# A change to a kernel

A Trainium2 kernel in raw Bass. Each change is traced through the code before it is run; then its result is given, and at the end why.

## The inputs

From the reference program:

~~~python
D_MODEL = 1024
BATCH = 1
SEQ = 256
DEPTH = 1
MEM_LEN = 256
EPS = 1e-6
D_FF = 2816
FFN_RES_WEIGHT = 0.5
CONV_A_WIDTH = D_MODEL
CONV_A_K = 3
SSM_D_INNER = 2 * D_MODEL
SSM_HEAD_DIM = 64
SSM_HEADS = SSM_D_INNER // SSM_HEAD_DIM
SSM_GROUPS = 4
SSM_STATE = 128
SSM_CONV_K = 4
SSM_CHUNK = 128
SSM_CONV_CH = SSM_D_INNER + 2 * SSM_GROUPS * SSM_STATE
XATTN_HEADS = 4
XATTN_HEAD_DIM = D_MODEL // XATTN_HEADS
XATTN_SCALE = 1.0 / math.sqrt(XATTN_HEAD_DIM)
IN_SIZES = (CONV_A_WIDTH, CONV_A_WIDTH, CONV_A_WIDTH,
            SSM_D_INNER, SSM_CONV_CH, SSM_HEADS,
            D_MODEL, D_MODEL)
D_IN_PROJ = sum(IN_SIZES)
IN_SPLITS = tuple(int(v) for v in np.cumsum(IN_SIZES)[:-1])
DEPTH_2 = 2
N_A_LAYERS = DEPTH_2 // 2
N_B_LAYERS = DEPTH_2 - N_A_LAYERS
GDN_HEADS = 6
GDN_DK = 128
GDN_DV = 128
GDN_QK_W = GDN_HEADS * GDN_DK
GDN_V_W = GDN_HEADS * GDN_DV
CONV_K = 4
CHUNK = 64
SWA_HEADS = 12
SWA_KV_HEADS = 2
SWA_DH = 64
SWA_GROUP = SWA_HEADS // SWA_KV_HEADS
def setup_inputs(seed=0):
    out = dict(first_inputs(seed))
    for name, value in second_inputs(seed + 1).items():
        if name != "x":
            out[name + "_2"] = value
    return out
def setup_inputs(seed=0):
    import zlib
    import numpy as np
    out = dict(_drawn_inputs(seed))
    spreads = {}
    factors = {'ffn1_norm': 3.738,
     'ssm_conv_b': 3.065,
     'ssm_d': 6.445,
     'ssm_norm': 4.315,
     'xattn_norm': 8.0,
     'mem_norm': 8.0,
     'ffn2_norm': 6.115,
     'ln_mix_2': 3.074,
     'ln_ffn_2': 2.882,
     'ln_mem_2': 8.0,
     'gdn_norm_2': 5.333,
     'swa_sinks_2': 43.401,
     'ln_kv_2': 8.0}
    for name, (base, spread) in spreads.items():
        noise = np.random.default_rng([zlib.crc32(name.encode()), seed]).standard_normal(out[name].shape)
        drawn = base * np.exp(spread * noise) if base else spread * noise
        out[name] = jnp.asarray(drawn.astype(out[name].dtype))
    for name, factor in factors.items():
        out[name] = (out[name] * factor).astype(out[name].dtype)
    return out
~~~

## The kernel

This version passes the check below. Parts that the changes do not touch are left out, as marked.

~~~python
from contextlib import ExitStack
import numpy as np
import concourse.bass as bass
from concourse import mybir
F32 = mybir.dt.float32
F32R = mybir.dt.float32r
I32 = mybir.dt.int32
ALU = mybir.AluOpType
ACT = mybir.ActivationFunctionType
AX = mybir.AxisListType
P = 128
S = 256
# ... lines 13 to 33 left out
ORDER = [
# ... lines 35 to 39 left out
    ("mem2k", 2, "row"), ("mem2v", 2, "pair"), ("ba", 1, "row"), ("qkv", 9, "row"),
# ... lines 41 to 45 left out
KIND = {name: kind for name, _, kind in ORDER}
# ... lines 47 to 71 left out
HEADS = {"xatt": ["x"] * 4, "matt0": ["m"] * 4, "att2": ["m"] * 4 + ["s"] * 12}
PER = {"xatt": 1, "matt0": 2, "att2": 2}
HEAD0 = {"xatt": 0, "matt0": 4, "att2": 8}
OUT0 = {"xatt": 0, "matt0": 4, "att2": 6}
ATT2 = [("R", 0), ("R", 1), ("T", 0), ("T", 1), ("T", 2), ("R", 2), ("O", 0), ("T", 3), ("T", 4), ("O", 1), ("T", 5), ("T", 6),
        ("R", 3), ("O", 2), ("T", 7), ("T", 8), ("O", 3), ("T", 9), ("T", 10), ("O", 4), ("T", 11), ("T", 12), ("O", 5),
        ("T", 13), ("T", 14), ("O", 6), ("T", 15), ("O", 7)]
# ... lines 79 to 85 stand in the diff
U0 = {}
_u = 0
# ... lines 88 to 93 stand in the diff
_p = 0
for _name, _n in [(g, 8) for g in GAINS] + [
        ("conv_a", 24), ("ssm_conv", 96), ("ssm_conv_b", 24), ("ssm_d", 16), ("ssm_norm", 16),
        ("dt_bias", 1), ("a_log", 1), ("gdn_conv", 72), ("gdn_norm", 1), ("gdn_dt_bias", 1),
        ("gdn_a_log", 1), ("sinks", 12), ("inv_freq", 1), ("eps", 1)]:
    PC[_name] = _p
# ... lines 100 to 108 left out
for _i, _name in enumerate(NORM):
    STAT[_name] = _i + 1
TURN = {n: i for i, n in enumerate([n for n in NORM if n != "final"])}
SPL = {n: i for i, n in enumerate(["ffn0", "mix", "xattn", "ffn1", "mix_a", "ffn2", "kv", "mix_b", "ffn3"])}
# ... lines 113 to 117 left out
XN = {n: i for i, n in enumerate(["mix", "xattn", "mix_a", "kv", "out"])}
def build(nc, x_in, mem_in, mem2_in, pos_in, w_in, par_in, ident_in, ones_in, tri_in, lvl_in, rope_in,
          band_in, out):
    ctx = ExitStack()
    with ctx:
        at = [(nc.sbuf_base + 31) // 32 * 32]
        names = [0]
        def place(name, shape, dt, kb):
            names[0] += 1
            return nc.alloc_sbuf_tensor_at(f"{name}_{names[0]}", shape, dt, offset=at[0] + int(kb * 1024))
# ... lines 128 to 133 left out
        HB = 88
        h_hi = place("h_hi", [P, FT, S], F32R, HB)
        h_lo = place("h_lo", [P, FT, S], F32R, HB + 22)
        WB = HB + 44
        CB = WB + 68
        ident = place("ident", [P, P], F32, CB)
        ones = place("ones", [P, P], F32, CB + 0.5)
        tri = place("tri", [P, 384], F32, CB + 1)
# ... lines 142 to 169 left out
        x_dt = place("x_dt", [P, 4, 2, 512], F32, HB)
        cbm = place("cbm", [P, 4, 384], F32, HB + 16)
        bc = [place("bc", [P, 4, S], F32, WB + 16 + 4 * i) for i in range(2)]
        dec = [place("dec", [P, 4, 384], F32, kb_) for kb_ in (HB + 38, WB + 56, WB + 62)]
# ... lines 174 to 183 left out
        qkv = place("qkv", [P, 18, S], F32, WB)
# ... lines 185 to 188 left out
        lt = place("lt", [P, 6, 384], F32, WB + 38)
        a_t = place("a_t", [P, 6, 384], F32, WB + 47)
        kb = place("kb", [P, 6, S], F32, HB + 12)
        l2sq = [place("l2sq", [P, 2, S], F32, WB + 20 + 2 * i) for i in range(4)]
        grow = [place("grow", [P, S], F32, HB + i) for i in range(7)]
        lrow = place("lrow", [P, S], F32, HB + 8)
        brow = place("brow", [P, S], F32, HB + 9)
        pick = place("pick", [P, 6, P], F32, HB + 18)
        ones_at = place("ones_at", [P, 76], F32, CB + 7.3125)
        ostat = place("ostat", [P, 3, 12], F32, CB + 7.625)
        iX = place("iX", [P, GS, P], F32, HB)
        iY = place("iY", [P, GS, P], F32, HB + 6)
        iQ = place("iQ", [P, GS, P], F32, HB + 12)
        iE = [place("iE", [P, GS, P], F32, HB + 18 + 6 * i) for i in range(2)]
        gdec = place("gdec", [P, 6, 384], F32, HB + 24)
        lvl = place("lvl", [P, 7, P], F32, HB + 33)
        vb = place("vb", [P, 2, 6, P], F32, HB + 37)
        vn = [place("vn", [P, 6, P], F32, HB + 18 + 3 * i) for i in range(2)]
        r1 = place("r1", [P, 6, P], F32, HB + 12)
        og = place("og", [P, 4, 3, P], F32, HB)
        osq = [place("osq", [P, 3, P], F32, HB + 15 + 1.5 * i) for i in range(2)]
        kz = place("kz", [P, 2, 2, S], F32, HB + 8)
        vz = place("vz", [P, 2, 2, 2, P], F32, HB + 12)
        mkz = place("mkz", [P, 4, S], F32, HB + 16)
        mvz = place("mvz", [P, 2, 4, P], F32, HB + 30)
# ... lines 214 to 223 left out
        bank = [ctx.enter_context(nc.psum_tensor(f"bank{i}", [P, 2, S], F32)) for i in range(8)]
# ... lines 225 to 235 left out
        unit_done, unit_free = sem("unit_done"), sem("unit_free")
        s0_done, acc_part, x_up, x_turned, x_in_done = sem("s0_done"), sem("acc_part"), sem("x_up"), sem("x_turned"), sem("x_in_done")
        n_sq, n_sd, n_rs, n_xn, n_t, n_hi, n_lo = [sem(f"norm_{s}") for s in ("sq", "sd", "rs", "xn", "t", "hi", "lo")]
        m_sq, m_sum, m_sd, m_rs, m_t, mem_hi, mem_lo = [sem(f"mem_{s}") for s in ("sq", "sum", "sd", "rs", "t", "hi", "lo")]
        for s in ("loaded_x0", "loaded_x1", "loaded_par", "loaded_const", "loaded_mem", "loaded_mem2", "loaded_lvl", "loaded_pos", "loaded_band",
                  "ffn_act", "ffn_t", "ffn_hi", "ffn_lo", "short_act", "short_cv", "conv_tap", "conv_first", "conv_act", "short_hi",
# ... lines 242 to 248 stand in the diff
        W = sems
        def bank_of(u):
            return bank[5 + u % 3]
        def done(stage, n=None):
            return P0[stage] + 2 * (NUM[stage] if n is None else n)
        def x_at(name, s):
            change = NORM[name][0]
            k = UPDATES.index(change)
            return 4 * k + (4 if s else 3 if KIND.get(change) == "proj" else 2)
        def stat_of(name, what):
            o = 6 * (STAT[name] % 2) + 2 * ("sum", "root", "rstd").index(what)
# ... lines 260 to 276 left out
        def att2_unit(what, i):
            return U0["att2"] + ATT2.index((what, i))
# ... lines 279 to 281 left out
        ROW_STEPS = ["alog", "abs", "exp", "one", "ln", "den", "rec", "ratio", "log1p", "tiny", "sum", "dt", "la", "ones", "scan"]
        GDN_STEPS = ["zero", "bias"] + ROW_STEPS + ["bexp", "bone", "brec"]
        def chain(eng, s, steps, name, make):
            i = steps.index(name)
# ... lines 286 to 288 left out
        def unit_of(stage, what, i):
            n = att_seq(len(HEADS[stage]), PER[stage]).index((what, i))
# ... lines 291 to 302 left out
        def flat(b):
            return b[:].rearrange("p a c -> p (a c)")
        def quads(b, n=4):
            return b[:].rearrange("p a (k c) -> p (a k) c", k=2)[:, 0:n, :]
# ... lines 307 to 310 left out
        def _(sp):
            for q, (c, h) in enumerate(PIECES):
# ... lines 313 to 321 left out
        @block.gpsimd
        def _(pool):
            def lows(a, n):
                for q in range(a, n):
                    pool.wait_ge(hi_made, q + 1)
# ... lines 327 to 332 stand in the diff
                for c in range(2):
                    nc.gpsimd.tensor_tensor(iE[i % 2][:, 6 * c:6 * c + 6, :], lt[:, :, 256 * c:256 * c + P],
                                            lvl[:, i:i + 1, :].to_broadcast([P, 6, P]), ALU.mult).then_inc(W["lev_p"], 1)
            level(1)
            for li, lev in enumerate(LEVELS[:-1]):
                if li < 4:
                    lows(P0["wo0"] + li, P0["wo0"] + li + 1)
                pool.wait_ge(unit_done, U0[f"inv{lev}"] + 3)
                level(li + 2)
            lows(P0["wo0"] + 4, NPIECE)
        @block.tensor
        def _(pe):
            mm = nc.tensor.matmul
            def row_stage(name, hi, lo, ready=None, tiles=2, sub=None, halves=(0, 1)):
                j0, n = sub or (0, NUM[name])
                for j in range(j0, j0 + n):
# ... lines 349 to 351 left out
                    elif G0[name] + j > 3:
                        pe.wait_ge(row_free, G0[name] + j - 3)
                    for h in halves:
                        q = P0[name] + 2 * j + h
                        pe.wait_ge(split_done, q + 1)
                        for t in range(tiles):
                            for k in range(4):
                                if ready and j == j0 and t == 0:
                                    ready(4 * h + k)
                                a = slice(k * S + t * P, k * S + t * P + P)
# ... lines 362 to 497 left out
            def start_unit(u):
                if u >= 3:
                    pe.wait_ge(unit_free, u - 2)
                return bank_of(u)
# ... lines 502 to 534 left out
            def attention(stage, q_of, k_of, v_of, probs, pt):
                heads, per, h0 = HEADS[stage], PER[stage], HEAD0[stage]
                def scores(i):
                    b = bank[i % 4]
                    if i >= 4:
                        pe.wait_ge(W["at_exp"], h0 + i - 3)
                    kind = heads[i]
# ... lines 542 to 554 left out
                for what, i in att_seq(len(heads), per):
                    b = start_unit(unit_of(stage, what, i))
                    if what == "T":
                        pe.wait_ge(W["at_p"], h0 + i + 1)
# ... lines 559 to 587 left out
            def x_turn(i):
                pe.wait_ge(W["conv_act"], 2 * i + 2)
# ... lines 590 to 635 left out
            pe.wait_ge(W["conv_act"], 12)
# ... lines 637 to 690 left out
            def gain_and_mem2():
                for n in range(2):
                    b = start_unit(U0["gfin"] + n)
                    pe.wait_ge(W["gain_diag"], 1)
                    for k in range(4):
                        m = mm(quads(b)[:, k, :], ones[:], gdiag[:, 4 * n + k, :], start=k == 0, stop=k == 3, skip_group_check=True)
                    m.then_inc(unit_done, 1)
                mem_sum(1, sq_main, bank[NB])
                pe.wait_ge(unit_free, U0["bacols"])
# ... lines 700 to 707 left out
            pe.wait_ge(W["picks"], 2)
            for j in range(9):
                row_stage("qkv", u_hi, u_lo, sub=(j, 1))
                if 2 <= j < 8:
                    n = j - 2
                    pe.wait_ge(W["gl_sq"], n + 1)
                    for t in range(2):
                        r = 2 * n + t + (26 if n >= 3 else 0)
                        m = mm(bank[NB][0:38, 0, :], ones_at[:, 37 - r:75 - r], l2sq[n % 4][:, t, :], start=r == 0, stop=r == 37)
                    m.then_inc(W["gl_sum"], 1)
# ... lines 718 to 724 stand in the diff
            pe.wait_ge(W["g_step"], len(GDN_STEPS))
            for c in range(2):
                m = nc.tensor.transpose(b[:, 0, 64 * c:64 * c + 38], grow[6][0:38, c * P:c * P + P], ident[0:38, 0:38])
            m.then_inc(unit_done, 1)
            pe.wait_ge(W["picks"], 3)
            spread("gc", 0, grow[6])
            spread("gc", 1, grow[6])
            row_stage("mq0", u_hi, u_lo, halves=(0,))
            pe.wait_ge(W["gl_rs"], 2)
            spread("gc", 2, grow[6])
            spread("kb", 0, brow)
            row_stage("mq0", u_hi, u_lo, halves=(1,))
            spread("kb", 1, brow)
            spread("kb", 2, brow)
            spread("kn", 0, lrow)
            def gate(j, h):
                g = G0["gz"] + j
                if h == 0:
                    pe.wait_ge(row_free, g - 3)
                nat_piece("gz", j, h, bank[g % 4 if j < 2 else NB], u_hi, u_lo)
# ... lines 745 to 778 stand in the diff
            pe.wait_ge(row_free, G0["gz"] + 2)
            for li, lev in enumerate(LEVELS):
                last = li == len(LEVELS) - 1
                for n in range(3):
                    b = start_unit(U0[f"inv{lev}"] + n)
                    pe.wait_ge(unit_free, U0[f"inv{lev}"] + n - 2)
                    pe.wait_ge(W["lev_p"], 2 * li + 2)
# ... lines 786 to 795 stand in the diff
                        if not last:
                            mm(b[:, s // 2, o], iY[:, 4 * n + s, :], iQ[:, 4 * n + s, :], start=True, stop=True)
# ... lines 798 to 803 stand in the diff
                    bb = b[:].rearrange("p a (k c) -> p (a k) c", k=2)
                    for h in range(3):
                        m = fn(bb[:, h, :], 3 * n + h)
                    m.then_inc(unit_done, 1)
            memory = attention("matt0", lambda i: [mq[64 * (i % 2):64 * (i % 2) + 64, i // 2, :]],
                               lambda i: [mk[0][64 * (i % 2):64 * (i % 2) + 64, i // 2, :]],
                               lambda i, mc, t: mv[0][:, mc, i * 64:i * 64 + 64], pr_m, pt_s)
            next(memory)
            six("v0", lambda o, h: mm(o, iY[:, h, :], vb[:, 0, h, :], start=True, stop=True))
            gate(2, 0)
            next(memory)
            pe.wait_ge(unit_free, U0["v0"] + 2)
            six("lv", lambda o, h: mm(o, lt[:, h, P:S], vn[0][:, h, :], start=True, stop=True))
            gate(2, 1)
            next(memory)
            pe.wait_ge(unit_free, U0["lv"] + 2)
            six("v1", lambda o, h: mm(o, iY[:, 6 + h, :], r1[:, h, :], start=True, stop=True))
# ... lines 821 to 823 left out
            for n in range(4):
                b = start_unit(U0["o"] + n)
                c, g = n // 2, n % 2
                for t in range(3):
                    h = 3 * g + t
                    m = mm(quads(b)[:, t, :], a_t[:, h, c * P:c * P + P], vn[0][:, h, :], start=True, stop=c == 0)
                    if c:
                        m = mm(quads(b)[:, t, :], a_t[:, h, S:384], vn[1][:, h, :], start=False, stop=True)
# ... lines 832 to 837 left out
            for n in range(4):
# ... lines 839 to 842 left out
                for t in range(3):
                    m = nc.tensor.transpose(quads(b)[:, t, :], og[:, n, t, :], ident[:])
# ... lines 845 to 893 left out
            def heads_out(o):
                b = start_unit(att2_unit("O", o))
                pe.wait_ge(unit_free, att2_unit("T", 2 * o + 1) + 1)
                for t in range(2):
                    h = 2 * o + t
                    for mc in range(2):
                        p0 = P if h >= 4 and mc else 0
# ... lines 901 to 960 left out
        def _(act):
# ... lines 962 to 1020 left out
            def ffn(f, early, before_down=None):
                name, norm = f"ffn{f}_up", f"ffn{f}"
                def gate(j, s):
                    r = 2 * j + s
                    if s:
                        act.wait_ge(piece_done, done(name, 2 * j + 2))
                    else:
                        act.wait_ge(s0_done, S0[name] + j + 1)
                    if j >= 2:
                        act.wait_ge(row_free, G0[name] + 2 * (j - 2) + s + 1)
                    fn(act_g[j % 2][:, s, :], bank[FB[r % 3]][:, 0, :], ACT.Silu,
                       scale=stat_of(norm, "rstd")[:, s:s + 1]).then_inc(W["ffn_act"], 1)
# ... lines 1033 to 1050 left out
            def attention(stage, scale, probs):
                heads, per, h0 = HEADS[stage], PER[stage], HEAD0[stage]
# ... lines 1053 to 1061 left out
                for i, kind in enumerate(heads):
                    act.wait_ge(W["at_max"], h0 + i + 1)
# ... lines 1064 to 1099 left out
            for p in range(2):
                a = P0["gate_a"] + 4 * p
                after(a + 1)
                for s in range(2):
# ... lines 1104 to 1107 left out
                    fn(y_a[:, s, 512 * p:512 * p + 512], flat(bank[(G0["gate_a"] + 2 * p + s) % 4]), ACT.Sigmoid).then_inc(row_free, 1)
# ... lines 1109 to 1124 left out
            def conv(stage, wname, bname, dst, k, n, then=lambda j: None):
# ... lines 1126 to 1136 left out
                def second(j):
                    act.wait_ge(row_free, G0[stage] + j + 1)
                    fn(dst[:, 2 * j:2 * j + 2, :], dst[:, 2 * j:2 * j + 2, :], ACT.Silu).then_inc(W["conv_act"], 1)
# ... lines 1140 to 1158 left out
            def evict(name, p, dst, what):
                for s in range(2):
# ... lines 1161 to 1164 left out
                    fn(dst[:, s, 512 * p:512 * p + 512], flat(bank[(G0[name] + 2 * p + s) % 4]), what).then_inc(row_free, 1)
            def bc_load(hg):
# ... lines 1167 to 1169 left out
                act.dma_start(bc[hg % 2][:].rearrange("p h s -> p (h s)"), src.to_broadcast([P, 4 * S])).then_inc(W[f"bc_landed{hg % 2}"], 16)
# ... lines 1171 to 1175 left out
            def y_square(g):
                for c in range(2):
                    i = 2 * g + c
                    act.wait_ge(W["y_gated"], i + 1)
                    fn(flat(y_bank(g, c)), z[:, c, 512 * g:512 * g + 512], ACT.Square, accum_out=ostat[:, 0, i:i + 1]).then_inc(W["g_sq"], 1)
# ... lines 1181 to 1238 left out
            def merged_hi(s):
                for d in range(2):
                    i = 2 * s + d
                    act.wait_ge(W["mg_t"], i + 1)
                    fn(four(u_hi, d, s), quads(bank[4 + i]), ACT.Copy).then_inc(W["m_hi"], 1)
# ... lines 1244 to 1270 left out
            def mem2_norm():
                mem_squares(1, sq_main)
                for n in range(2):
                    act.wait_ge(unit_done, U0["gfin"] + n + 1)
                    fn(gfin[:, 512 * n:512 * n + 512], flat(bank_of(U0["gfin"] + n)), ACT.Copy, scale=float(P)).then_inc(unit_free, 1)
# ... lines 1276 to 1296 left out
            def l2(j):
# ... lines 1298 to 1305 left out
                if 0 <= n < 6:
                    if n >= 4:
                        act.wait_ge(W["gl_sum"], n - 3)
                    act.wait_ge(W["conv_act"], 12 + n + 1)
                    fn(l2sq[n % 4][:], qkv[:, 2 * n:2 * n + 2, :], ACT.Square).then_inc(W["gl_sq"], 1)
                if j == 7:
                    act.wait_ge(W["gl_sum"], 6)
                    fn(lrow[0:38, :], bank[NB][0:38, 0, :], ACT.Sqrt, bias=col("eps", 0, 0, 38)).then_inc(W["gl_root"], 1)
# ... lines 1314 to 1318 left out
            def gate(j):
                act.wait_ge(piece_done, done("gz", j + 1))
                fn(gz[:, :, S * j:S * j + S], bank[(G0["gz"] + j) % 4 if j < 2 else NB][:], ACT.Silu).then_inc(row_free, 1)
            for n in range(3):
                act.wait_ge(W["gseg"], n + 1)
                fn(gdec[:, 2 * n:2 * n + 2, :], gdec[:, 2 * n:2 * n + 2, :], ACT.Exp).then_inc(W["gexp"], 1)
# ... lines 1325 to 1328 left out
            for li, lev in enumerate(LEVELS):
                for n in range(3):
                    u = U0[f"inv{lev}"] + n
                    act.wait_ge(unit_done, u + 1)
                    if li:
                        act.wait_ge(W["s_step"], 3 * (li - 1) + n + 1)
                    fn(iQ[:, 4 * n:4 * n + 4, :], bank_of(u)[:].rearrange("p a (k c) -> p (a k) c", k=2), ACT.Copy).then_inc(W["lev_q"], 1)
# ... lines 1336 to 1338 left out
            def o_square(n):
# ... lines 1340 to 1342 left out
                fn(osq[n % 2][:], quads(bank_of(U0["o"] + n), 3), ACT.Square).then_inc(W["go_sq"], 1)
# ... lines 1344 to 1355 left out
            for n in range(4):
                u, c, g = U0["on"] + n, n // 2, n % 2
                act.wait_ge(unit_done, u + 1)
                fn(u_hi[:, 3 * g:3 * g + 3, c * P:c * P + P], quads(bank_of(u), 3), ACT.Identity, scale=col("gdn_norm")).then_inc(W["go_hi"], 1)
# ... lines 1360 to 1397 left out
            def out_hi(o):
                u = att2_unit("O", o)
                act.wait_ge(unit_done, u + 1)
                fn(h_hi[:, out_tile("att2", o), :], bank_of(u)[:, 0, :], ACT.Copy).then_inc(W["at_hi"], 1)
# ... lines 1402 to 1440 left out
        def _(dve):
# ... lines 1442 to 1448 left out
            def lo_part(name, s, gain, hi=u_hi, lo=u_lo, turn=None):
                turn = turn or name
                a = slice(s * P, s * P + P)
                for kt in range(KT):
                    if kt % 4 == 0:
                        dve.wait_ge(n_hi, 16 * SPL[name] + 8 * s + kt + 4)
                    v.scalar_tensor_tensor(out=lo[:, kt, a], in0=turned(turn, s, kt), scalar=col(gain, kt), in1=hi[:, kt, a].bitcast(F32),
                                           op0=ALU.mult, op1=ALU.subtract).then_inc(n_lo, 1)
# ... lines 1457 to 1471 left out
            def hid_lo(f, j):
                dve.wait_ge(W["ffn_hi"], 11 * f + j + 1)
                a = slice(2 * j, 2 * j + 2)
                v.tensor_tensor(h_lo[:, a, :], bank[TB][:], h_hi[:, a, :].bitcast(F32), ALU.subtract).then_inc(W["ffn_lo"], 1)
# ... lines 1476 to 1535 left out
                do("la", lambda: v.tensor_scalar(q[1], q[dt], r[5][0:n, 0:1], -1.0, ALU.mult, ALU.mult))
# ... lines 1537 to 1541 left out
            def mem_norm(k, gain, sq, r, hi, lo):
# ... lines 1543 to 1551 left out
                for q in range(4):
                    dve.wait_ge(mem_hi, 4 * k + q + 1)
                    a = slice(2 * q, 2 * q + 2)
                    v.tensor_tensor(lo[:, a, :], sq[:, a, :], hi[:, a, :].bitcast(F32), ALU.subtract).then_inc(mem_lo, 1)
# ... lines 1556 to 1560 left out
            def attention(stage, scale, probs, pt):
                heads, per, h0 = HEADS[stage], PER[stage], HEAD0[stage]
                seq = att_seq(len(heads), per)
                def row_max(i):
                    dve.wait_ge(W["at_score"], h0 + i + 1)
                    v.tensor_reduce(stat(0, i), bank[i % 4][:], AX.X, ALU.max).then_inc(W["at_row"], 1)
                    dve.wait_ge(W["at_row"], h0 + i + 1)
# ... lines 1568 to 1571 left out
                def normalise(i):
                    p = probs[i % 4]
                    dve.wait_ge(W["at_exp"], h0 + i + 1)
# ... lines 1575 to 1580 left out
                def evacuate(n):
# ... lines 1582 to 1587 left out
                    else:
# ... lines 1589 to 1594 left out
                        v.tensor_tensor(lo, o, hi.bitcast(F32), ALU.subtract).then_inc(unit_free, 1)
# ... lines 1596 to 1612 left out
            for kt in range(KT):
                dve.wait_ge(n_hi, 2 * kt + 2)
                v.scalar_tensor_tensor(out=u_lo[:, kt, :], in0=xf[:, kt, :], scalar=col("ffn1_norm", kt), in1=u_hi[:, kt, :].bitcast(F32),
                                       op0=ALU.mult, op1=ALU.subtract).then_inc(n_lo, 2)
            dve.wait_ge(W["loaded_const"], 48)
            for s in range(2):
                for d in range(2):
                    dve.wait_ge(x_turned, 2 * s + d + 1)
                    v.tensor_copy(x[:, s, 512 * d:512 * d + 512], flat(bank[4 + 2 * s + d])).then_inc(x_in_done, 1)
# ... lines 1622 to 1648 left out
            for j in range(4):
# ... lines 1650 to 1653 left out
                v.tensor_tensor(h_lo[:, a, :], cc[:, a, :], h_hi[:, a, :].bitcast(F32), ALU.subtract).then_inc(W["short_lo"], 1)
            for p in range(2):
                for s in range(2):
# ... lines 1657 to 1661 left out
                    v.tensor_tensor(y_a[:, s, a], y_a[:, s, a], flat(bank[(G0["short_out"] + 2 * p + s) % 4]), ALU.mult).then_inc(row_free, 1)
# ... lines 1663 to 1667 left out
            def beside(j):
# ... lines 1669 to 1671 left out
                if j == 6:
                    u = U0["cols"]
                    dve.wait_ge(unit_done, u + 1)
                    v.tensor_copy(cols[:].rearrange("p a h -> p (a h)"), bank_of(u)[:, 0, 0:P]).then_inc(unit_free, 1)
                    dve.wait_ge(unit_free, u + 1)
                if 7 <= j < 11:
                    i = j - 7
                    for c in range(2):
                        u = U0["xn"] + 2 * i + c
                        dve.wait_ge(unit_done, u + 1)
                        v.tensor_tensor(x_dt[:, i, c, :].rearrange("p (h c) -> p h c", c=64),
                                        flat(bank_of(u)).rearrange("p (h c) -> p h c", c=64),
                                        cols[:, c, 8 * i:8 * i + 8].unsqueeze(2).to_broadcast([P, 8, 64]), ALU.mult).then_inc(unit_free, 1)
            cnt = taps("xbc", "ssm_conv", xbc, 4, 12, 0, beside)
            for g in range(4):
                u = U0["cb"] + g
                dve.wait_ge(unit_done, u + 1)
                v.tensor_tensor(cbm[:, g, :], flat(bank_of(u))[:, 0:384], tri[:], ALU.mult).then_inc(unit_free, 1)
# ... lines 1690 to 1698 left out
            def y_gate(g):
                dve.wait_ge(W["y_mm"], 2 * g + 2)
                a = slice(512 * g, 512 * g + 512)
                for c in range(2):
                    v.tensor_tensor(z[:, c, a], z[:, c, a], flat(y_bank(g, c)), ALU.mult).then_inc(W["y_gated"], 1)
# ... lines 1704 to 1720 left out
            for hg in range(NHG):
# ... lines 1722 to 1727 left out
                v.tensor_tensor(dec[hg % 3][:], dec[hg % 3][:], cbm[:, hg // 2:hg // 2 + 1, :].to_broadcast([P, 4, 384]), ALU.mult).then_inc(W["decay"], 1)
# ... lines 1729 to 1749 left out
            def merged_lo(i):
                s, d = i // 2, i % 2
                dve.wait_ge(W["m_hi"], i + 1)
                v.tensor_tensor(four(u_lo, d, s), quads(bank[4 + i]), four(u_hi, d, s).bitcast(F32), ALU.subtract).then_inc(W["m_lo"], 1)
# ... lines 1754 to 1768 left out
            def values(p):
                for s in range(2):
                    if s:
                        dve.wait_ge(piece_done, P0["mem_v"] + 4 * p + 4)
                    else:
                        dve.wait_ge(s0_done, S0["mem_v"] + p + 1)
                    v.tensor_copy(v_n[:, s, 512 * p:512 * p + 512], flat(bank[(G0["mem_v"] + 2 * p + s) % 4])).then_inc(row_free, 1)
# ... lines 1776 to 1798 left out
            dve.wait_ge(unit_free, U0["bacols"])
            dve.wait_ge(x_up, 4 * UPDATES.index("final"))
# ... lines 1801 to 1825 left out
            v.memset(ones_at[:], 0.0).then_inc(W["picks"], 1)
            dve.wait_ge(W["picks"], 1)
            v.memset(ones_at[:, 37:38], 1.0).then_inc(W["picks"], 1)
            for p0 in (0, 32):
                m = v.tensor_copy(pick[p0:p0 + 6, :, :], ident[p0:p0 + 6, p0:p0 + 6].unsqueeze(2).to_broadcast([6, 6, P]))
            m.then_inc(W["picks"], 1)
            gates = row_chain(W["g_step"], GDN_STEPS, grow, 6, 3, 6)
            SHARE = [1, 1, 3, 3, 4]
            def beside(j):
# ... lines 1835 to 1837 left out
                if j == 5:
                    chain(dve, W["g_step"], GDN_STEPS, "bone", lambda: v.tensor_scalar(grow[5][32:38, :], grow[6][32:38, :], 1.0, None, ALU.add))
                    chain(dve, W["g_step"], GDN_STEPS, "brec", lambda: v.reciprocal(grow[6][32:38, :], grow[5][32:38, :]))
                if j == 7:
                    dve.wait_ge(W["gl_root"], 1)
                    v.reciprocal(lrow[0:38, :], lrow[0:38, :]).then_inc(W["gl_rs"], 1)
                    dve.wait_ge(W["gl_rs"], 1)
                    v.tensor_tensor(brow[32:38, :], lrow[32:38, :], grow[6][32:38, :], ALU.mult).then_inc(W["gl_rs"], 1)
            taps("qkv", "gdn_conv", qkv, 4, 9, cnt, beside)
            u = U0["bacols"]
            dve.wait_ge(unit_done, u + 1)
            cf = cols[:].rearrange("p a h -> p (a h)")
            v.tensor_copy(cf[:, 0:P].rearrange("p (k c) -> p k c", c=64)[:, :, 0:38],
                          bank_of(u)[:, 0, 0:P].rearrange("p (k c) -> p k c", c=64)[:, :, 0:38]).then_inc(unit_free, 1)
            dve.wait_ge(unit_free, U0["bacols"] + 1)
            for n in range(3):
                u = U0["gc"] + n
                b = bank_of(u)
                dve.wait_ge(unit_done, u + 1)
                for t in range(2):
                    hh = 2 * n + t
                    v.tensor_scalar(gdec[:, hh, 0:S], b[:, t, :], cf[:, hh:hh + 1], 0.0, ALU.subtract, ALU.min)
                    m = v.tensor_scalar(gdec[:, hh, S:384], b[:, t, P:S], cf[:, 64 + hh:65 + hh], 0.0, ALU.subtract, ALU.min)
                m.then_inc(W["gseg"], 1)
                dve.wait_ge(W["gseg"], n + 1)
                dve.sem_inc(unit_free, 1)
# ... lines 1864 to 1905 stand in the diff
                v.tensor_copy(iX[:, 4 * n:4 * n + 4, :], quads(bank_of(u))).then_inc(unit_free, 1)
# ... lines 1907 to 1912 stand in the diff
                    if not last:
                        v.tensor_tensor(iX[:, a, :], iX[:, a, :], quads(bank_of(u0 + n)), ALU.subtract).then_inc(unit_free, 1)
                        v.tensor_tensor(iY[:, a, :], iY[:, a, :], quads(bank[n]), ALU.subtract).then_inc(W["lev_x"], 1)
                    else:
                        v.tensor_tensor(iY[:, a, :], iY[:, a, :], quads(bank[n]), ALU.subtract).then_inc(unit_free, 1)
# ... lines 1918 to 1920 left out
            for n in range(2):
                u = U0["v0"] + n
                dve.wait_ge(unit_done, u + 1)
                v.tensor_copy(vn[0][:, 3 * n:3 * n + 3, :], quads(bank_of(u), 3)).then_inc(unit_free, 1)
            next(memory)
            for n in range(2):
                u = U0["lv"] + n
                dve.wait_ge(unit_done, u + 1)
                v.tensor_tensor(r1[:, 3 * n:3 * n + 3, :], vb[:, 1, 3 * n:3 * n + 3, :], quads(bank_of(u), 3), ALU.subtract).then_inc(unit_free, 1)
            next(memory)
            for n in range(2):
                u = U0["v1"] + n
                dve.wait_ge(unit_done, u + 1)
                v.tensor_copy(vn[1][:, 3 * n:3 * n + 3, :], quads(bank_of(u), 3)).then_inc(unit_free, 1)
            next(memory)
            next(memory)
            def o_sum(n):
                dve.wait_ge(W["go_sq"], n + 1)
                v.tensor_reduce(ostat[:, 0, 3 * n:3 * n + 3], osq[n % 2][:], AX.X, ALU.add).then_inc(W["go_sum"], 1)
            def o_gated(n):
# ... lines 1941 to 1947 left out
                for t in range(3):
                    h = 3 * g + t
                    m = v.scalar_tensor_tensor(out=og[:, n, t, :], in0=quads(bank_of(u))[:, t, :], scalar=r[:, t:t + 1],
# ... lines 1951 to 1961 left out
            for n in range(4):
# ... lines 1963 to 1965 left out
                v.scalar_tensor_tensor(out=u_lo[:, 3 * g:3 * g + 3, a], in0=quads(bank_of(u), 3), scalar=col("gdn_norm"),
                                       in1=u_hi[:, 3 * g:3 * g + 3, a].bitcast(F32), op0=ALU.mult, op1=ALU.subtract).then_inc(unit_free, 1)
# ... lines 1968 to 2017 left out
            def rope(n):
# ... lines 2019 to 2022 left out
                v.tensor_tensor(rtmp[0][:], b[:], cs[:, 0:1, :].to_broadcast([P, 2, S]), ALU.mult).then_inc(W["rope_cs"], 1)
                v.tensor_tensor(rtmp[1][:], b[:], cs[:, 1:2, :].to_broadcast([P, 2, S]), ALU.mult).then_inc(W["rope_cs"], 1)
# ... lines 2025 to 2045 left out
            def turned_out(n):
                u = att2_unit("R", n)
                dve.wait_ge(unit_done, u + 1)
                if n == 0:
                    v.tensor_copy(kz[0:64, 0, :, :], bank_of(u)[0:64])
                    v.tensor_copy(kz[64:P, 1, :, :], bank_of(u)[64:P]).then_inc(unit_free, 1)
                else:
                    v.tensor_copy(q2[:, 2 * n - 2:2 * n, :], bank_of(u)[:]).then_inc(unit_free, 1)
            def probs_out(i):
# ... lines 2055 to 2057 left out
                v.tensor_copy(flat(pt_s[i % 4])[:, 0:n], flat(bank_of(u))[:, 0:n]).then_inc(unit_free, 1)
            def out_lo(o):
                u, t = att2_unit("O", o), out_tile("att2", o)
                dve.wait_ge(W["at_hi"], OUT0["att2"] + o + 1)
                v.tensor_tensor(h_lo[:, t, :], bank_of(u)[:, 0, :], h_hi[:, t, :].bitcast(F32), ALU.subtract).then_inc(unit_free, 1)
# ... lines 2063 to 2065 left out
            v.tensor_copy(ident_r[:], ident[:]).then_inc(W["band_up"], 1)
# ... lines 2067 to 2110 left out
def _constants():
    i = np.arange(P)
    tri = np.zeros((P, 384), np.float32)
    keep = (i[None, :] >= i[:, None]).astype(np.float32)
    tri[:, 0:P], tri[:, P:2 * P], tri[:, 2 * P:] = keep, 1.0, keep
    lvl = np.zeros((P, 7, P), np.float32)
# ... lines 2117 to 2132 left out
    return np.eye(P, dtype=np.float32), np.full((P, P), 1.0 / P, np.float32), tri, lvl, rot, inv, band
# ... lines 2134 to 2147 left out
def kernel(**inputs):
# ... lines 2149 to 2151 left out
    ident, ones, tri, lvl, rot, inv, band = _constants()
# ... lines 2153 to 2206 left out
~~~

## The check

Each version is built for the chip and then run in the instruction-level simulator with its race detector on. The run must end, and the outputs must be finite and agree with the reference within bounds. A version can fail by a data race, a semaphore race, a deadlock, NaN or inf, wrong values, a read of memory that it has not written, or a refusal by the build. The simulator fills memory that was never written with NaN and refuses most reads of bytes that still belong to an earlier tile. The race detector takes semaphore waits and drains, with what follows from them, as order. Queue order serves between TensorE's matmuls and transposes, except in the row-tile case below; on another engine it does not order a compute instruction's write after an earlier compute instruction's read, whatever the distance. It also counts as data races, when nothing orders them, two engines on one PSUM bank and 32-partition quadrant, reads included; two matmuls from different row tiles of one tiling mode into one bank and quadrant; and two Pool instructions in which different Q7 cores both read or both write the same 16 partitions, the cores being counted from each operand's start partition. A wait on an engine's compute instruction covers its earlier compute instructions. Most reads of SBUF or PSUM bytes last written under another tensor's name are refused, padding included.

## Change 1, to the kernel above

~~~diff
--- before.py
+++ after.py
@@ -79,7 +79,7 @@
 GS = 12
 LEVELS = [2, 4, 8, 16, 32, 64]
 SMALL = [("cols", 1), ("xn", 8), ("cb", 4), ("xatt", 8), ("gfin", 2),
-         ("bacols", 1), ("gc", 3), ("kb", 3), ("kn", 3), ("qn", 3), ("vb", 4), ("la", 12), ("x0", 3)]
+         ("bacols", 1), ("gc", 3), ("kb", 3), ("kn", 3), ("la", 6), ("x0", 3)]
 SMALL += [(f"inv{b}", 3) for b in LEVELS]
 SMALL += [("v0", 2), ("matt0_a", 1), ("lv", 2), ("matt0_b", 1), ("v1", 2), ("matt0_c", 2), ("o", 4), ("matt0_d", 2), ("on", 4),
           ("att2", 28)]
@@ -88,6 +88,9 @@
 for _name, _n in SMALL:
     U0[_name] = _u
     _u += _n
+EXTRA = [("qn", 0), ("qn", 1), ("qn", 2), ("vb", 0), ("vb", 1), ("vb", 2), ("vb", 3), ("at", 0), ("at", 1), ("at", 2), ("at", 3),
+         ("at", 4), ("at", 5)]
+EXTRA_AT = {lev: EXTRA[2 * i:2 * i + 2 if i < 5 else None] for i, lev in enumerate(LEVELS)}
 GAINS = ["ffn1_norm", "mix_norm", "mem_norm", "xattn_norm", "ffn2_norm", "ln_mem_2", "final_norm",
          "ln_mix_a", "ln_ffn_a", "ln_kv_2", "ln_mix_b", "ln_ffn_b", "ln_final_2"]
 PC = {}
@@ -242,7 +245,7 @@
                   "short_lo", "row_step", "scratch", "bc_landed0", "bc_landed1", "seg", "seg_exp", "decay", "x_d", "y_mm", "y_gated",
                   "g_sq", "g_sd", "g_rs", "g_n", "y_t", "y_hi", "y_lo", "mg_part", "merged", "mg_t", "m_hi", "m_lo", "at_score",
                   "at_max", "at_row", "at_exp", "at_den", "at_p", "at_hi", "sink_up", "band_up", "at_rec", "rope_cs", "zeroed", "mem_heads", "s_step", "gl_sq", "gl_sum",
-                  "gl_root", "gl_rs", "picks", "g_step", "gseg", "gexp", "gdecay", "lev_e", "lev_p", "lev_q", "lev_x", "go_sq",
+                  "gl_root", "gl_rs", "picks", "g_step", "gseg", "ex_done", "ex_free", "gexp", "gdecay", "lev_e", "lev_p", "lev_q", "lev_x", "go_sq",
                   "go_sum", "go_root", "go_rs", "go_hi", "rope_tab", "rope_sin", "rope_t", "gain_diag", "out_made",
                   "out_done"):
             sem(s)
@@ -327,6 +330,10 @@
                     nc.gpsimd.tensor_tensor(w_lo[:, q % RAW, :], raw[:, q % RAW, :],
                                             w_hi[:, q % HI, :].bitcast(F32), ALU.subtract).then_inc(split_done, 1)
             lows(0, P0["wo0"])
+            for n in range(3):
+                pool.wait_ge(W["gexp"], n + 1)
+                nc.gpsimd.tensor_tensor(gdec[:, 2 * n:2 * n + 2, :], gdec[:, 2 * n:2 * n + 2, :],
+                                        tri[:].unsqueeze(1).to_broadcast([P, 2, 384]), ALU.mult).then_inc(W["gdecay"], 1)
             pool.wait_ge(W["loaded_lvl"], 16)
             pool.wait_ge(unit_free, U0["x0"])
             def level(i):
@@ -718,7 +725,7 @@
             def spread(stage, n, rows_):
                 b = start_unit(U0[stage] + n)
                 for t in range(2):
-                    p0 = 0 if stage in ("gc", "qn") else 32
+                    p0 = 0 if stage == "gc" else 32
                     m = mm(b[:, t, :], pick[p0:p0 + 6, 2 * n + t, :], rows_[p0:p0 + 6, :], start=True, stop=True)
                 m.then_inc(unit_done, 1)
             b = start_unit(U0["bacols"])
@@ -745,34 +752,37 @@
             gate(0, 0)
             spread("kn", 1, lrow)
             spread("kn", 2, lrow)
-            spread("qn", 0, lrow)
-            gate(0, 1)
-            spread("qn", 1, lrow)
-            spread("qn", 2, lrow)
-            def values(n):
-                c, h0 = n // 2, 3 * (n % 2)
-                b = start_unit(U0["vb"] + n)
-                for h in range(3):
-                    m = nc.tensor.transpose(quads(b)[:, h, :], qkv[:, 12 + h0 + h, c * P:c * P + P], ident[:])
-                m.then_inc(unit_done, 1)
-            pe.wait_ge(W["conv_act"], 21)
-            values(0)
+            for h in range(6):
+                if h == 2:
+                    gate(0, 1)
+                b = start_unit(U0["la"] + h)
+                if h == 0:
+                    pe.wait_ge(unit_free, U0["la"])
+                mm(b[:, 0, :], qkv[:, 6 + h, 0:P], kb[:, h, :], start=True, stop=True)
+                mm(b[:, 1, 0:P], qkv[:, 6 + h, P:S], kb[:, h, P:S], start=True, stop=True).then_inc(unit_done, 1)
             gate(1, 0)
-            values(1)
-            values(2)
-            values(3)
-            gate(1, 1)
-            for n in range(12):
-                h = n // 2
-                b = start_unit(U0["la"] + n)
-                if n == 0:
-                    pe.wait_ge(unit_free, U0["vb"])
-                r = kb[:, h] if n % 2 == 0 else qkv[:, h]
-                mm(b[:, 0, :], qkv[:, 6 + h, 0:P], r, start=True, stop=True)
-                mm(b[:, 1, 0:P], qkv[:, 6 + h, P:S], r[:, P:S], start=True, stop=True).then_inc(unit_done, 1)
+            def extra(kind, n):
+                e = EXTRA.index((kind, n))
+                b = bank[3 + e % 2]
+                if e >= 2:
+                    pe.wait_ge(W["ex_free"], e - 1)
+                if kind == "qn":
+                    for t in range(2):
+                        m = mm(b[:, t, :], pick[0:6, 2 * n + t, :], lrow[0:6, :], start=True, stop=True)
+                elif kind == "vb":
+                    c, h0 = n // 2, 3 * (n % 2)
+                    for h in range(3):
+                        m = nc.tensor.transpose(quads(b)[:, h, :], qkv[:, 12 + h0 + h, c * P:c * P + P], ident[:])
+                else:
+                    pe.wait_ge(W["ex_free"], 3)
+                    mm(b[:, 0, :], qkv[:, 6 + n, 0:P], qkv[:, n, :], start=True, stop=True)
+                    m = mm(b[:, 1, 0:P], qkv[:, 6 + n, P:S], qkv[:, n, P:S], start=True, stop=True)
+                m.then_inc(W["ex_done"], 1)
             for n in range(3):
+                if n == 1:
+                    gate(1, 1)
                 b = start_unit(U0["x0"] + n)
-                pe.wait_ge(W["lev_x"], 1)
+                pe.wait_ge(W["lev_x"], 2 if n else 1)
                 for s in range(4):
                     m = nc.tensor.transpose(b[:, s // 2, s % 2 * P:s % 2 * P + P], iY[:, 4 * n + s, :], ident[:])
                 m.then_inc(unit_done, 1)
@@ -786,10 +796,14 @@
                     for s in range(4):
                         m = mm(b[:, s // 2, s % 2 * P:s % 2 * P + P], iE[(li + 1) % 2][:, 4 * n + s, :], iX[:, 4 * n + s, :], start=True, stop=True)
                     m.then_inc(unit_done, 1)
+                for kind, n in EXTRA_AT[lev]:
+                    if kind == "vb":
+                        pe.wait_ge(W["conv_act"], 21)
+                    extra(kind, n)
                 for n in range(3):
                     pe.wait_ge(W["lev_q"], 3 * li + n + 1)
                     if li:
-                        pe.wait_ge(W["lev_x"], 1 + 3 * (li - 1) + n + 1)
+                        pe.wait_ge(W["lev_x"], 2 + 3 * (li - 1) + n + 1)
                     b, b2 = bank_of(U0[f"inv{lev}"] + n), bank[n]
                     for s in range(4):
                         o = slice(s % 2 * P, s % 2 * P + P)
@@ -798,6 +812,7 @@
                         m = mm(b2[:, s // 2, o], iQ[:, 4 * n + s, :], iY[:, 4 * n + s, :], start=True, stop=True)
                     m.then_inc(W["s_step"], 1)
             pe.wait_ge(unit_free, U0["v0"])
+            pe.wait_ge(W["ex_free"], len(EXTRA))
             def six(stage, fn):
                 for n in range(2):
                     b = start_unit(U0[stage] + n)
@@ -1864,42 +1879,44 @@
             def scaled(stage, n):
                 u = U0[stage] + n
                 dve.wait_ge(unit_done, u + 1)
-                a = slice(2 * n, 2 * n + 2) if stage == "qn" else slice(6 + 2 * n, 8 + 2 * n)
+                a = slice(6 + 2 * n, 8 + 2 * n)
                 if stage == "kb":
                     v.tensor_tensor(kb[:, 2 * n:2 * n + 2, :], qkv[:, a, :], bank_of(u)[:], ALU.mult).then_inc(unit_free, 1)
                 else:
-                    v.scalar_tensor_tensor(out=qkv[:, a, :], in0=bank_of(u)[:], scalar=float(P) ** -0.5 if stage == "qn" else 1.0,
-                                           in1=qkv[:, a, :], op0=ALU.mult, op1=ALU.mult).then_inc(unit_free, 1)
+                    v.tensor_tensor(qkv[:, a, :], bank_of(u)[:], qkv[:, a, :], ALU.mult).then_inc(unit_free, 1)
             scaled("kb", 0)
             scaled("kb", 1)
             scaled("kb", 2)
             copy_rows("mq0", lambda j: mq[:])
             for n in range(3):
                 scaled("kn", n)
-            for n in range(3):
-                scaled("qn", n)
-            for n in range(4):
-                u, c, h0 = U0["vb"] + n, n // 2, 3 * (n % 2)
+            dve.wait_ge(W["gdecay"], 3)
+            for h in range(6):
+                u = U0["la"] + h
                 dve.wait_ge(unit_done, u + 1)
-                v.tensor_tensor(vb[:, c, h0:h0 + 3, :], quads(bank_of(u), 3),
-                                cf[:, 64 * c + 32 + h0:64 * c + 35 + h0].unsqueeze(2).to_broadcast([P, 3, P]), ALU.mult).then_inc(unit_free, 1)
-            for n in range(3):
-                dve.wait_ge(W["gexp"], n + 1)
-                v.tensor_tensor(gdec[:, 2 * n:2 * n + 2, :], gdec[:, 2 * n:2 * n + 2, :],
-                                tri[:].unsqueeze(1).to_broadcast([P, 2, 384]), ALU.mult).then_inc(W["gdecay"], 1)
-            dve.wait_ge(W["gdecay"], 3)
-            for n in range(12):
-                u, h = U0["la"] + n, n // 2
-                dve.wait_ge(unit_done, u + 1)
-                v.tensor_tensor((lt if n % 2 == 0 else a_t)[:, h, :], flat(bank_of(u))[:, 0:384], gdec[:, h, :], ALU.mult).then_inc(unit_free, 1)
+                v.tensor_tensor(lt[:, h, :], flat(bank_of(u))[:, 0:384], gdec[:, h, :], ALU.mult).then_inc(unit_free, 1)
+            def extra(kind, n):
+                e = EXTRA.index((kind, n))
+                b = bank[3 + e % 2]
+                dve.wait_ge(W["ex_done"], e + 1)
+                if kind == "qn":
+                    a = slice(2 * n, 2 * n + 2)
+                    i = v.scalar_tensor_tensor(out=qkv[:, a, :], in0=b[:], scalar=float(P) ** -0.5, in1=qkv[:, a, :], op0=ALU.mult, op1=ALU.mult)
+                elif kind == "vb":
+                    c, h0 = n // 2, 3 * (n % 2)
+                    i = v.tensor_tensor(vb[:, c, h0:h0 + 3, :], quads(b, 3),
+                                        cf[:, 64 * c + 32 + h0:64 * c + 35 + h0].unsqueeze(2).to_broadcast([P, 3, P]), ALU.mult)
+                else:
+                    i = v.tensor_tensor(a_t[:, n, :], flat(b)[:, 0:384], gdec[:, n, :], ALU.mult)
+                i.then_inc(W["ex_free"], 1)
             dve.wait_ge(unit_free, U0["x0"])
             dve.wait_ge(W["loaded_lvl"], 16)
             for c in range(2):
-                v.tensor_tensor(iE[0][:, 6 * c:6 * c + 6, :], lt[:, :, 256 * c:256 * c + P],
-                                lvl[:, 0:1, :].to_broadcast([P, 6, P]), ALU.mult).then_inc(W["lev_e"], 1)
-            dve.wait_ge(W["lev_e"], 2)
-            v.tensor_tensor(iY[:], ident[:].unsqueeze(1).to_broadcast([P, GS, P]), iE[0][:], ALU.subtract).then_inc(W["lev_x"], 1)
-            dve.wait_ge(W["lev_x"], 1)
+                a = slice(6 * c, 6 * c + 6)
+                v.tensor_tensor(iE[0][:, a, :], lt[:, :, 256 * c:256 * c + P], lvl[:, 0:1, :].to_broadcast([P, 6, P]), ALU.mult).then_inc(W["lev_e"], 1)
+                dve.wait_ge(W["lev_e"], c + 1)
+                v.tensor_tensor(iY[:, a, :], ident[:].unsqueeze(1).to_broadcast([P, 6, P]), iE[0][:, a, :], ALU.subtract).then_inc(W["lev_x"], 1)
+            dve.wait_ge(W["lev_x"], 2)
             for n in range(3):
                 u = U0["x0"] + n
                 dve.wait_ge(unit_done, u + 1)
@@ -1907,6 +1924,8 @@
             for li, lev in enumerate(LEVELS):
                 last = li == len(LEVELS) - 1
                 u0 = U0[f"inv{lev}"]
+                for kind, n in EXTRA_AT[lev]:
+                    extra(kind, n)
                 for n in range(3):
                     a = slice(4 * n, 4 * n + 4)
                     dve.wait_ge(W["s_step"], 3 * li + n + 1)
~~~

### Trace

1. The hunks in order.
- SMALL drops `qn` and `vb`, and shrinks `la` from 12 to 6; later U0 values and banks `5 + u % 3` shift.
- EXTRA lists 13 items (qn 3, vb 4, at 6). EXTRA_AT gives two per level for levels 2 to 32, and the rest at 64.
- Semaphores `ex_done` and `ex_free` are new.
- The Pool engine takes the `gdec * tri` product, after `lows(0, P0["wo0"])`.
- `spread` loses its qn case.
- PE: `la` makes only the kb products; qn, vb and `at` go to `extra`, on banks 3 and 4, inside the level loop; `gate(1, 1)` moves into the x0 loop; the `lev_x` thresholds rise by 1, except that of x0 with n=0.
- PE waits `ex_free` 13 before `six`.
- DVE: `la` writes lt only; `extra` is added; iY is made in two halves; extras run at each level's head.

2. Counts. EXTRA[0:2] is qn0, qn1 (li=0); EXTRA[2:4] is qn2, vb0; EXTRA[4:6] is vb1, vb2; EXTRA[6:8] is vb3, at0; EXTRA[8:10] is at1, at2; `EXTRA[10:None]` is at3, at4, at5. All 13 are covered. PE waits `ex_free >= e - 1` for e >= 2, so item e-2 has left bank 3 + e%2. The `at` items wait for 3, which means all the qn results. PE issues each level's extras before the matmuls that raise `s_step`, and DVE takes the extras before its `s_step` waits, so the two orders agree. No cycle appears here.

3. `lev_x`: two increments come from the iY halves, then 3 per level except the last. PE at li waits 2+3(li-1)+n+1, so 3 for li=1, n=0. x0 with n=0 reads iY[0:4], inside the first half iY[0:6], after `lev_x` 1; n=1 and n=2 wait for 2. This agrees.

4. Can the Pool product stall the gates? `lows(0, P0["wo0"])` must end before `gdecay`, then DVE makes lt and iY, then PE reaches `gate(1, 1)`. Pool therefore has to split to wo0 while `gate(1, 1)` and both halves of `gate(2, ...)` are unconsumed. The earlier code ran four wo0 pieces further (li 0 to 3) with `gate(2, ...)` unconsumed, because `level(li + 2)` stands behind each. Needing one more piece outstanding is less than needing four more, so the ring size is enough for Pool. The maker of `hi_made` is in omitted lines.

5. Legality of the Pool product: gdec and tri are both SBUF, partitions start at 0, and Pool touches no PSUM. `wait_ge(W["gexp"], n + 1)` orders it after ACT, and DVE waits `gdecay` 3 before using gdec. It closes for the `la` use.

6. Banks 3 and 4. bank[n] with n up to 2 serves `s_step`, units use 5 to 7, and `wait_ge(row_free, G0["gz"] + 2)` puts gates 0 and 1 out of bank g%4 before the loop. `gate(2, ...)` on NB and the attention banks follow `ex_free` 13. NB's value is not printed, but the reader of its earlier sums, `lrow` by ACT, is ordered through `gl_rs`. Nothing found.

7. Moved reads: what do the extras read, and do those bytes survive? Before, all qn work ended ahead of the `x0` stage. Now qn0 runs in level 2, as `mm(b[:, t, :], pick[0:6, 2 * n + t, :], lrow[0:6, :], ...)`. The placements (none is in the diff) are:
- `pick` [P,6,P] F32 at HB+18, 3 KiB: HB+18 to HB+21.
- `iE[0]` [P,12,P] at HB+18, 6 KiB: HB+18 to HB+24.
- `lrow` [P,S], 1 KiB: HB+8 to HB+9.
- `iY`, 6 KiB: HB+6 to HB+12.
- `iE[1]`: HB+24 to HB+30.
- `gdec` [P,6,384], 9 KiB: HB+24 to HB+33.

8. Who writes before qn0? DVE, before x0, does `v.tensor_tensor(iE[0][:, a, :], lt..., lvl...)`. For c=0 it fills HB+18 to HB+21, precisely pick, on all 128 partitions. Then `v.tensor_tensor(iY[:, a, :], ident..., iE[0]...)` fills HB+6 to HB+12; iY slots 4 and 5 lie on lrow. PE's x0 transposes wait `lev_x` 2, so both writes are complete before PE arrives at the extras of level 2. Is there any rewrite of pick or lrow in between? None in the printed lines: pick is copied once before `qkv`, and lrow is made in the `j == 7` part of `beside`.

9. So qn0's first matmul reads `pick[0:6, 0, :]` where iE[0] was last written, and `lrow[0:6, :]` where iY was last written. No other schedule exists: semaphores enforce the order write, then read. The check refuses most reads of bytes last written under another tensor's name. Had the read been allowed, q would be scaled by iY-derived numbers.

10. Are there unordered pairs too? Pool's `level(2)` writes iE[0] once `unit_done` reaches U0["inv2"]+3, raised by the three inv2 units. PE issues qn0 and qn1 after those units, and nothing makes Pool wait for the extras, so Pool's write of HB+18 and the read of pick are unordered. That is a race as well. qn2 at li=1 reads lrow, while DVE may be writing iY[:, 4:8] of level 2, since PE has not yet waited for that `lev_x`.

11. The `at` extras: `v.tensor_tensor(a_t[:, n, :], flat(b)[:, 0:384], gdec[:, n, :], ...)` at li=3 and later. Pool's `level(1)` has written iE[1] over HB+24 to HB+30, which is gdec heads 0 to 3. at0 would read iE[1]'s bytes under gdec's name. The same fault recurs, later in the run.

12. The vb extras: vb sits at HB+37 to HB+43, clear of lvl (HB+33 to HB+36.5). qkv at WB to WB+18 is still alive, and `cf` was copied earlier. PE waits `conv_act` 21. No overlap is printed for these.

13. Weighing. The deferred qn work outlives two of its operands. Ranked by first contact: the qn0 matmul reading pick and lrow after iE[0] and iY have taken their bytes happens on every schedule, at the first extra. The Pool race on the same bytes depends on the same reading matmul, with Pool's write in place of DVE's, but that write comes after Pool's wait and startup, so the refused read should be met ahead of it. The gdec reads come levels later. The forecast is a refused read of another tensor's data, with a data race as the alternative report.

Verdict before the run: it reads memory that it has not written, or goes out of bounds (chance of passing: 2 in 100).

### Result

The version read memory that it had not written, or went out of bounds.

~~~text
RuntimeError: Attempt to read data for sbuf tensor pick_113_161 (id: 118) accessed memory that's potentially conflicting with
  - iE_119_167 (line 130, 
~~~

## Trying a fix

Step 9 found this: `pick_113_161` is `pick`, read by the first `qn` matmul, and `iE_119_167` is `iE[0]`, which took its bytes. The message is cut after "line 130". `lrow` under `iY` (step 9) and `gdec` under `iE[1]` (step 11) need surviving copies too.

~~~diff
--- before.py
+++ after.py
@@ -207,4 +207,6 @@
         lvl = place("lvl", [P, 7, P], F32, HB + 33)
         vb = place("vb", [P, 2, 6, P], F32, HB + 37)
+        pick_q = place("pick_q", [P, 6, P], F32, HB + 30)
+        lrow_q = place("lrow_q", [P, S], F32, HB + 37)
         vn = [place("vn", [P, 6, P], F32, HB + 18 + 3 * i) for i in range(2)]
         r1 = place("r1", [P, 6, P], F32, HB + 12)
@@ -769,5 +771,5 @@
                 if kind == "qn":
                     for t in range(2):
-                        m = mm(b[:, t, :], pick[0:6, 2 * n + t, :], lrow[0:6, :], start=True, stop=True)
+                        m = mm(b[:, t, :], pick_q[0:6, 2 * n + t, :], lrow_q[0:6, :], start=True, stop=True)
                 elif kind == "vb":
                     c, h0 = n // 2, 3 * (n % 2)
@@ -1895,4 +1897,5 @@
                 u = U0["la"] + h
                 dve.wait_ge(unit_done, u + 1)
+                v.tensor_copy(a_t[:, h, :], gdec[:, h, :])
                 v.tensor_tensor(lt[:, h, :], flat(bank_of(u))[:, 0:384], gdec[:, h, :], ALU.mult).then_inc(unit_free, 1)
             def extra(kind, n):
@@ -1908,7 +1911,9 @@
                                         cf[:, 64 * c + 32 + h0:64 * c + 35 + h0].unsqueeze(2).to_broadcast([P, 3, P]), ALU.mult)
                 else:
-                    i = v.tensor_tensor(a_t[:, n, :], flat(b)[:, 0:384], gdec[:, n, :], ALU.mult)
+                    i = v.tensor_tensor(a_t[:, n, :], flat(b)[:, 0:384], a_t[:, n, :], ALU.mult)
                 i.then_inc(W["ex_free"], 1)
             dve.wait_ge(unit_free, U0["x0"])
+            v.tensor_copy(pick_q[0:6, :, :], ident[0:6, 0:6].unsqueeze(2).to_broadcast([6, 6, P]))
+            v.tensor_copy(lrow_q[0:6, :], lrow[0:6, :])
             dve.wait_ge(W["loaded_lvl"], 16)
             for c in range(2):
~~~

The selector goes to HB+30 to HB+33, the `gdec` tail that `iE[1]` leaves alone; the row goes to HB+37, which `vb` takes only after `ex_done` 4. `a_t` keeps the decay until each `at` product. `unit_free` and `lev_x` cover the copies. The risks are an unprinted tensor still live in `a_t`'s bytes at this slightly earlier first write, and a hidden PSUM or slot conflict. Both look modest, since each place already served nearby. Chance of passing: 77 in 100.

The patched version passed the check.

The run confirms that the patched version passes; it was not run on a chip, and no hunk was run alone. The patch cures the fault: the deferred reads keep their operands, and all 13 extras stay in the level loop. Its price is eight added DVE copies; `pick_q` and `lrow_q` take 4 KiB of bytes that `gdec` and `vb` use at other times. Taking only qn back ahead of `la`, as before the change, is another place to mend the qn part (not run). That `a_t`'s bytes are free at the earlier write rested on left-out lines.

## Why change 1 failed

The rule that decides is the check's: most reads of bytes last written under another tensor's name are refused, and this matmul's read is one of them. Both orders are forced, since PE reaches the extras only after `lev_x` 2.

The kernel before was protected because `spread("qn", ...)` and all 12 `la` products ran ahead of the level data, and DVE held its `iE[0]` write behind `dve.wait_ge(unit_free, U0["x0"])`, as Pool held its `iE` writes behind `pool.wait_ge(unit_free, U0["x0"])`.

A chip would be harmed: the code leaves level data in those bytes, so q would be scaled by wrong numbers (not run).

The trace in hindsight. Steps 7 to 9 decided it: the overlap and the forced order.

Step 4 is false in "Needing one more piece outstanding": `gate(1, 0)` also follows the later `la` products, which wait for banks that DVE frees only after `gdecay`, so it is two more; still below four.

Step 10 is false in "DVE may be writing": the unit `inv4` with n = 2 waits `unit_free` for all three inv2 frees, and DVE's `iY[:, 4:8]` write precedes the third. Its Pool race stands by the code, not run; in the patched version the qn matmuls read `pick_q`, which Pool's `iE[0]` write does not touch.

Step 11's `gdec` fault holds, not run alone; the patched version copies the decay into `a_t` before `unit_free` lets Pool write `iE[1]`.

Steps 4 and 6 lean on left-out lines.

To carry over. When a change defers reads past a point where new tensors are first written, compare the placed byte ranges of every operand of the moved instructions, small selector and row tensors included, with the tensors written in between.
